# A change to a kernel

A Trainium2 kernel in raw Bass. Each change is traced through the code before it is run; then its result is given, and at the end why.

## The inputs

From the reference program:

~~~python
D_MODEL = 1024
BATCH = 1
SEQ = 256
DEPTH = 1
POOL_WINDOWS = (2, 4, 8, 16)
POOL_GROUPS = len(POOL_WINDOWS)
POOL_GROUP_W = 128
POOL_W = POOL_GROUPS * POOL_GROUP_W
GDN_HEADS = 8
GDN_DK = 128
GDN_DV = 128
GDN_W = GDN_HEADS * GDN_DK
GDN_CONV = 4
GDN_CHUNK = 64
N_BRANCH = 2
IN_SPLITS = (POOL_W,
             POOL_W + 3 * GDN_W,
             POOL_W + 4 * GDN_W,
             POOL_W + 4 * GDN_W + GDN_HEADS,
             POOL_W + 4 * GDN_W + 2 * GDN_HEADS)
IN_W = POOL_W + 4 * GDN_W + 2 * GDN_HEADS + N_BRANCH * D_MODEL
N_EXPERTS = 32
TOP_K = 4
EXPERT_HIDDEN = D_MODEL
SWIGLU_LIMIT = 7.0
SWIGLU_ALPHA = 1.702
MOE_BLOCK = 128
RMS_EPS = 1e-6
ADA_INIT_SCALE = 0.5
kernel_name = "hybrid_pool_gdn_moe_adaln"
_drawn_inputs = setup_inputs
def setup_inputs(seed: int = 0) -> dict:
    key = jax.random.key(seed)
    ks = jax.random.split(key, 26)
    L, D = DEPTH, D_MODEL
    nrm = lambda k, shape: jax.random.normal(k, shape, jnp.float32)
    fan = lambda k, shape, fan_in: nrm(k, shape) * fan_in ** -0.5
    dt = jnp.exp(jax.random.uniform(ks[11], (L, GDN_HEADS), jnp.float32,
                                    minval=math.log(1e-3), maxval=math.log(1e-1)))
    return {
        "x": nrm(ks[0], (BATCH, SEQ, D)),
        "c": nrm(ks[1], (BATCH, D)),
        "ada_w": fan(ks[2], (L, D, 6 * D), D) * ADA_INIT_SCALE,
        "ada_b": 0.01 * nrm(ks[3], (L, 6 * D)),
        "norm_mix_g": 1.0 + 0.05 * nrm(ks[4], (L, D)),
        "norm_ffn_g": 1.0 + 0.05 * nrm(ks[5], (L, D)),
        "w_in": fan(ks[6], (L, D, IN_W), D),
        "conv_w": fan(ks[7], (L, GDN_CONV, 3 * GDN_W), GDN_CONV),
        "pool_w": fan(ks[8], (L, POOL_GROUPS, POOL_GROUP_W, POOL_GROUP_W), POOL_GROUP_W),
        "pool_scale": 1.0 + 0.05 * nrm(ks[9], (L, POOL_W)),
        "a_log": jnp.log(jax.random.uniform(ks[10], (L, GDN_HEADS), jnp.float32, minval=1.0, maxval=16.0)),
        "dt_bias": dt + jnp.log(-jnp.expm1(-dt)),
        "gdn_norm_g": 1.0 + 0.05 * nrm(ks[12], (L, GDN_DV)),
        "w_pool_out": fan(ks[13], (L, POOL_W, D), POOL_W),
        "w_gdn_out": fan(ks[14], (L, GDN_W, D), GDN_W),
        "w_out": fan(ks[15], (L, D, D), D),
        "router_w": fan(ks[16], (L, D, N_EXPERTS), D),
        "router_b": 0.01 * nrm(ks[17], (L, N_EXPERTS)),
        "exp_w1": fan(ks[18], (L, N_EXPERTS, D, 2 * EXPERT_HIDDEN), D),
        "exp_b1": 0.01 * nrm(ks[19], (L, N_EXPERTS, 2 * EXPERT_HIDDEN)),
        "exp_w2": fan(ks[20], (L, N_EXPERTS, EXPERT_HIDDEN, D), EXPERT_HIDDEN),
        "exp_b2": 0.01 * nrm(ks[21], (L, N_EXPERTS, D)),
        "final_norm_g": 1.0 + 0.05 * nrm(ks[22], (D,)),
    }
def setup_inputs(seed=0):
    import zlib
    import numpy as np
    out = dict(_drawn_inputs(seed))
    spreads = {}
    factors = {'ada_b': 3.364,
     'norm_mix_g': 3.447,
     'pool_scale': 5.152,
     'a_log': 3.572,
     'gdn_norm_g': 7.455,
     'router_b': 49.232,
     'exp_b1': 64.0,
     'exp_b2': 64.0,
     'norm_ffn_g': 8.0}
    for name, (base, spread) in spreads.items():
        noise = np.random.default_rng([zlib.crc32(name.encode()), seed]).standard_normal(out[name].shape)
        drawn = base * np.exp(spread * noise) if base else spread * noise
        out[name] = __import__('jax').numpy.asarray(drawn.astype(out[name].dtype))
    for name, factor in factors.items():
        out[name] = (out[name] * factor).astype(out[name].dtype)
    return out
~~~

## The kernel

This version passes the check below. Parts that the changes do not touch are left out, as marked.

~~~python
from contextlib import ExitStack
import numpy as np
import concourse.bass as bass
from concourse import mybir
F32 = mybir.dt.float32
I32 = mybir.dt.int32
U32 = mybir.dt.uint32
ALU = mybir.AluOpType
ACT = mybir.ActivationFunctionType
AX = mybir.AxisListType
P = 128
D = 1024
S = 256
T = S // P
KC = D // P
HEADS = 8
HG = 4
HALF = P // 2
POOL_BANK = (2, 0, 1, 3)
LEVELS = (8, 16, 32, 64)
OCT = 8
WINDOWS = (2, 4, 8, 16)
POOL_W = 512
GDN_W = 1024
TAPS = 4
E = 32
TOPK = 4
SLOTS = 64
# ... lines 29 to 34 stand in the diff
ALPHA = 1.702
COL_POOL = 0
COL_QKV = POOL_W
COL_Z = COL_QKV + 3 * GDN_W
COL_BA = COL_Z + GDN_W
COL_GATE = COL_BA + 2 * HEADS
ROW_C = 0
ROW_ADA_B = 8
ROW_G1 = 56
ROW_G2 = 64
ROW_POOL = 72
ROW_GDN = 76
ROWS = 77
CONST = {}
_at = 0
for _name, _w in (("ident", P), ("ones", P), ("firsts", 1), ("causal", P), ("near", P), ("cross", P), ("strict", P), ("before", P),
                  ("octs", P), ("octs64", HALF), ("lane", OCT), ("off8T", HALF), ("off16T", HALF),
                  ("off32T", HALF), ("iota", S + 1), ("row", 1),
                  ("pick", 63), ("qscale", 1), ("count", len(WINDOWS) * 16), ("expert", E), ("sixteen", 2 * HEADS)):
    CONST[_name] = (_at, _w)
    _at += _w
CONST_W = _at
def constants():
    c = np.zeros((P, CONST_W), np.float32)
    r, q = np.meshgrid(np.arange(P), np.arange(P), indexing="ij")
    near = (r // HALF == q // HALF) & (r <= q)
    def put(name, a):
        o, w = CONST[name]
        c[:, o:o + w] = a
    put("ident", r == q)
    put("ones", 1.0)
    put("firsts", r[:, :1] % 32 == 0)
    put("causal", r <= q)
    put("near", near)
    put("cross", np.where(q < HALF, -1.0 * ((r > q) & (r < HALF)), 1.0 * near))
    put("strict", r > q)
    put("before", r < q)
    rh, qh = r[:, :HALF] % HALF, q[:, :HALF]
    for s in LEVELS[:3]:
        off = (rh // (2 * s) == qh // (2 * s)) & (qh // s % 2 == 1) & (rh // s % 2 == 0)
        put(f"off{s}T", off)
    put("octs", r // OCT == q // OCT)
    put("octs64", rh // OCT == qh // OCT)
    put("lane", r[:, :OCT] % OCT == q[:, :OCT])
    put("iota", np.arange(S + 1))
    e = np.arange(E)[None, :]
    put("expert", (r[:, :E] % SLOTS == e) & (r[:, :E] % SLOTS < E))
    put("row", np.arange(P)[:, None])
    put("sixteen", r[:, :16] % 32 == q[:, :16])
    put("pick", np.arange(63) == 31)
    put("qscale", np.where(np.arange(P) % 32 < HEADS // 4, P, 1)[:, None])
# ... lines 86 to 88 left out
def program(nc, x, c, ada_w, ada_b, norm_mix_g, norm_ffn_g, w_in, conv_w, pool_w, pool_scale, a_log,
            dt_bias, gdn_norm_g, w_pool_out, w_gdn_out, w_out, router_w, router_b, exp_w1, exp_b1,
            exp_w2, exp_b2, final_norm_g, const, out):
    with ExitStack() as ctx:
# ... lines 93 to 121 left out
        mod_dram = nc.dram_tensor("mod_rows_dram", (4, D), F32).ap()
        dealt_dram = nc.dram_tensor("dealt_rows_dram", (2, D), F32).ap()
# ... lines 124 to 128 left out
        ones = const_tile("ones")
# ... lines 130 to 199 left out
        fin_g = take(D)
# ... lines 201 to 216 left out
        bank = [ctx.enter_context(nc.psum_tensor(f"bank{i}", [P, 512], F32)) for i in range(8)]
# ... lines 218 to 236 left out
        landed = [sem(f"landed{i}") for i in range(RING)]
        upper_in = [sem(f"upper_in{i}") for i in range(2)]
        used = [sem(f"used{i}") for i in range(RING)]
# ... lines 240 to 356 left out
        pe_actT = sem("pe_actT")
        act_actT = sem("act_actT")
# ... lines 359 to 368 left out
        def cut(w, lo, n=CW):
            return w[0, :, lo:lo + n].rearrange("(c p) n -> p c n", p=P)
        def slot_as(i, c):
            return ring[:, i, :, :].rearrange("p c n -> p (c n)").rearrange("p (c n) -> p c n", c=c)
# ... lines 373 to 383 left out
        chunks += [("gate1", cut(w_in, COL_GATE + D + CW * i)) for i in range(2)]
# ... lines 385 to 390 left out
        USES = len(chunks) // RING
        assert len(chunks) % RING == 0
        w1_dram = exp_w1.rearrange("l e (p c) n -> (l e) p c n", p=P)
        w2_dram = exp_w2.rearrange("l e (b p h c) n -> (l e) b p h (c n)", b=2, h=2, p=P)
        spare = [store[:, (RING + i) * 4096:(RING + i + 1) * 4096] for i in range(2)]
        def w_slot(n, j, k):
            return ring[:, n % RING, k, j * P:(j + 1) * P]
        block = ctx.enter_context(nc.Block())
        def further_blocks(eng, body):
            eng.wait_ge(vec_route, 1)
            last = eng.value_load(blocks_i[0:1, 2 * P + E:2 * P + E + 1], min_val=E - 2, max_val=MAX_BLOCKS - 2) + 1
            with eng.Fori(1, last) as n:
                body(n)
            return last
        def at_least(eng, sem_, value):
            if not isinstance(value, int) or value > 0:
                eng.wait_ge(sem_, value)
        def expert_of(eng, n):
            return eng.value_load(blocks_i[0:1, bass.ds(n, 1)], min_val=0, max_val=E - 1)
        def first_block_of(eng, e):
            return eng.value_load(blocks_i[0:1, bass.ds(e + (2 * P - 1), 1)], min_val=1, max_val=MAX_BLOCKS - 1)
        def start_of(eng, n):
            return eng.value_load(blocks_i[0:1, bass.ds(n + P, 1)], min_val=0, max_val=S - SLOTS)
        @block.sync
        def _(sp):
            sp.dma_start(rows[ROW_C:ROW_C + 8, :], c.rearrange("b (r n) -> (b r) n", n=P)).then_inc(c_in, 16)
            sp.dma_start(consts[:, 0:2 * P + 1], const[:, 0:2 * P + 1]).then_inc(const_in, 16)
            for t in range(T):
                sp.dma_start(xt[:, t, :], x[0, t * P:(t + 1) * P, :]).then_inc(x_in, 16)
            for n, (kind, src) in enumerate(chunks):
                if n >= RING:
                    sp.wait_ge(used[n % RING], n // RING)
                dst = ring[:, n % RING, :, :]
                if kind in parts_of:
                    dst = slot_as(n % RING, parts_of[kind])
                if n in chunk_no["qkv"][:2]:
                    sp.dma_start(dst[:, 0:4, :], src[:, 0:4, :]).then_inc(upper_in[n - 2], 16)
                else:
                    sp.dma_start(dst, src).then_inc(landed[n % RING], 16)
                if n == RING - 1:
                    for m in chunk_no["qkv"][:2]:
                        sp.dma_start(ring[:, m, 4:8, :], chunks[m][1][:, 4:8, :]).then_inc(landed[m], 16)
                if n == RING - 1:
                    sp.dma_start(consts[:, 2 * P + 1:CONST_W], const[:, 2 * P + 1:CONST_W]).then_inc(tables_in, 16)
            def chunk_of(e, s):
                return w1_dram[e, :, 2 * s:2 * s + 2, :] if s < 4 else w2_dram[e, s - 4]
            def to_ring(e, places, blocks_before):
                for s in places:
                    sp.wait_ge(used[s], blocks_before + USES)
                    if isinstance(e, int) and e in (0, E - 1) and s in (3, 5):
                        sp.dma_start(slot_as(s, 2)[:, 0, :], chunk_of(e, s)[:, 0, :])\
                            .then_inc(hidden_in if s == 3 else last_in, 16)
# ... lines 443 to 450 stand in the diff
                at = slice(i * SLOTS, i * SLOTS + E)
                sp.dma_start(b1_rows[at, :], exp_b1[0][:, i * D:(i + 1) * D]).then_inc(b_in, 16)
                sp.dma_start(b2_rows[at, :], exp_b2[0][:, i * 512:(i + 1) * 512]).then_inc(b_in, 16)
# ... lines 454 to 466 stand in the diff
                cut_ = slice((i % 2) * 512, (i % 2 + 1) * 512)
                sp.wait_ge(vec_out, i + 1)
                sp.dma_start(out[0, (i // 2) * P:(i // 2 + 1) * P, cut_], fin[:, i // 2, cut_]).then_inc(out_done, 16)
            sp.wait_ge(out_done, 16 * 2 * T)
        @block.gpsimd
        def _(pool):
            pool.wait_ge(vec_hT, 1)
            pool.dma_start(pw, pool_w[0].rearrange("g p n -> p g n")).then_inc(early_in, 16)
            for i in range(2):
                pool.dma_start(wba[:, :, 16 * i:16 * i + 16], cut(w_in, COL_BA, 2 * HEADS)).then_inc(early_in, 16)
            pool.dma_start(small[:, 0:8], dt_bias[0].partition_broadcast(P)).then_inc(early_in, 16)
            pool.dma_start(small[:, 8:16], a_log[0].partition_broadcast(P)).then_inc(early_in, 16)
            pool.dma_start(rb[:, :], router_b[0].partition_broadcast(P)).then_inc(early_in, 16)
            pool.dma_start(rw[:, :, :], router_w[0].rearrange("(c p) n -> p c n", p=P)).then_inc(early_in, 16)
            for i in range(8):
                pool.wait_ge(act_silu, i + 1)
                src = qkv[:, 2 * i:2 * i + 2, :].rearrange("p a s -> p (a s)")
                nc.gpsimd.tensor_tensor(sq[:, i, :], src, src, ALU.mult).then_inc(pool_sq, 1)
            pool.wait_ge(vec_modrows, 2)
            for src, row in ((mod_rows, shift_rows), (g2_rows, scale_rows)):
                nc.gpsimd.tensor_copy(row.rearrange("r (c p) -> r p c", c=KC),
                                      src[:, :].rearrange("r (p c) -> r p c", c=KC)).then_inc(pool_dealt, 1)
            pool.wait_ge(pool_dealt, 2)
            pool.dma_start(mod_dram.rearrange("a (b n) -> (a b) n", n=512), mod_rows[:, :]).then_inc(mod_stored, 16)
            for k, row in enumerate((shift_rows, scale_rows)):
                pool.dma_start(dealt_dram[k].rearrange("(c h p) -> h c p", c=KC, h=2),
                               row[2 + 2 * k:4 + 2 * k, :].rearrange("r (c p) -> r c p", c=KC)).then_inc(mod_stored, 16)
            pool.wait_ge(mod_stored, 16 * 3)
            pool.dma_start(gt1_row, mod_dram[0].partition_broadcast(P)).then_inc(mod_stored, 16)
            for g in range(2):
                for t in range(T):
                    pool.wait_ge(vec_l, 2 * g + t + 1)
                    nc.gpsimd.tensor_tensor(oct_diag[:, t], decay[:, t], over_heads(const_tile("octs")),
                                            ALU.mult).then_inc(pool_off, 1)
                for t in range(T):
                    pool.wait_ge(act_decay, 4 * g + 2 + t + 1)
                    nc.gpsimd.tensor_tensor(decayT[:, t], decayT[:, t], over_heads(const_tile("causal")),
                                            ALU.mult).then_inc(pool_decay, 1)
                for i, s in enumerate(LEVELS[:3]):
                    for t in (range(T) if i else (1, 0)):
                        if i:
                            pool.wait_ge(pe_prod, 8 * g + 2 * (i - 1) + t + 1)
                        else:
                            pool.wait_ge(act_lT, 4 * g + 3 - 2 * t)
                        nc.gpsimd.tensor_tensor(off[:, t], lT[:, t], const_tile(f"off{s}T").unsqueeze(1)
                                                .to_broadcast([P, HG, HALF]), ALU.mult).then_inc(pool_off, 1)
            pool.wait_ge(vec_w, 2)
            for b in range(4):
                pool.wait_ge(vec_o, b + 1)
                nc.gpsimd.tensor_tensor(o_sq[:, b, :], o_flat[:, b, :], o_flat[:, b, :], ALU.mult).then_inc(pool_osq, 1)
            pool.wait_ge(mod_rows_in, 16 * 4)
# ... lines 518 to 532 stand in the diff
                          ada_b.rearrange("l (r n) -> (l r) n", n=P)).then_inc(rows_in, 16)
            for j in range(TAPS):
                act.dma_start(conv_rows[24 * j:24 * j + 24, :],
                              conv_w[0, j, :].rearrange("(r n) -> r n", n=P)).then_inc(rows_in, 16)
            for row, src, n in ((ROW_G1, norm_mix_g, 8), (ROW_G2, norm_ffn_g, 8), (ROW_POOL, pool_scale, 4),
                                (ROW_GDN, gdn_norm_g, 1)):
                act.dma_start(rows[row:row + n, :], src.rearrange("l (r n) -> (l r) n", n=P)).then_inc(rows_in, 16)
            act.dma_start(mod_rows[:, :], ada_b[0, 2 * D:6 * D].rearrange("(r n) -> r n", n=512)).then_inc(rows_in, 16)
            for b in range(4):
                act.dma_start(g2_rows[2 * b:2 * b + 2, :],
                              norm_ffn_g[0].rearrange("(r n) -> r n", n=512)).then_inc(rows_in, 16)
            act.wait_ge(pe_c, 1)
            nc.scalar.activation(c_act[:, :], bank[7][:, 0:8], ACT.Silu).then_inc(act_c, 1)
            act.wait_ge(x_in, 16 * T)
            for t in range(T):
                nc.scalar.activation(region_y[:, 4 * t:4 * t + 4, :].rearrange("p c s -> p (c s)"), xt[:, t, :],
                                     ACT.Square, accum_out=stat[:, 0, t:t + 1]).then_inc(act_xsq, 1)
            act.wait_ge(act_xsq, 2)
            act.wait_ge(vec_eps, 1)
            nc.scalar.activation(stat[:, 0, 2:4], stat[:, 0, 0:2], ACT.Sqrt, scale=1.0 / D,
                                 bias=small[:, 16:17]).then_inc(act_xsq, 1)
            for i, n in enumerate(chunk_no["ada"]):
                act.wait_ge(used[n], 1)
                at_least(act, pe_adacol, i // 2)
                nc.scalar.activation(ada_row[i % 2], bank[5][:, :], ACT.Copy).then_inc(act_adarow, 1)
            for i in range(12):
                if i == 11:
                    act.wait_ge(pe_bastrips, 1)
                    nc.scalar.activation(ba_strips, bank[5][:, 0:S], ACT.Copy).then_inc(act_bastrips, 1)
                act.wait_ge(vec_conv, i + 1)
                a = qkv[:, 2 * i:2 * i + 2, :]
                nc.scalar.activation(a, a, ACT.Silu).then_inc(act_silu, 1)
            act.wait_ge(pe_ba, 1)
            act.wait_ge(vec_ba, 1)
            nc.scalar.activation(heads_in[:, BETA], bank[4][:, 0:32].rearrange("p (t n) -> p t n", t=T)[:, :, 0:8],
                                 ACT.Sigmoid).then_inc(act_ba, 1)
            for i in range(4):
                if i == 2:
                    act.wait_ge(vec_ba, 2)
                    nc.scalar.activation(heads_in[:, EMAG], heads_in[:, MAG], ACT.Exp, scale=-1.0)
                    nc.scalar.activation(small[:, 24:32], small[:, 8:16], ACT.Exp).then_inc(act_ba, 1)
                act.wait_ge(pe_pair, 14 + i + 1)
                nc.scalar.activation(region_y[:, 2 * i:2 * i + 2, :], pair((14 + i) % 4),
                                     ACT.Sigmoid).then_inc(act_pair, 1)
            act.wait_ge(pe_ssq, 1)
            nc.scalar.activation(norms, bank[4][:, 0:S], ACT.Sqrt, scale=const_tile("qscale"),
                                 bias=small[:, 17:18]).then_inc(act_norm, 1)
            act.wait_ge(vec_g, 2)
            nc.scalar.activation(heads_in[:, EG:KDF + 1], heads_in[:, EG:KDF + 1], ACT.Exp).then_inc(act_ba, 1)
            def z_copy(i):
                act.wait_ge(pe_z, i + 1)
                nc.scalar.activation(region_z[:, 2 * i:2 * i + 2, :], pair(7), ACT.Silu).then_inc(act_z, 1)
# ... lines 585 to 587 left out
            for g in range(2):
# ... lines 589 to 597 left out
                def lT_copy(t):
                    act.wait_ge(pe_lT, 2 * g + 2 - t)
                    for half in (slice(0, HALF), slice(HALF, P)):
                        ins = nc.scalar.activation(lT[half, t], quad(3)[half, :, half], ACT.Copy)
                    ins.then_inc(act_lT, 1)
# ... lines 603 to 606 left out
                for t in (1, 0):
                    act.wait_ge(pe_nat, 2 * g + 2 - t)
                    for out_, b, what in ((kbg if t else kdec, 3 * t + 1, BEG if t else KDF), (vb, 3 * t + 2, BETA)):
                        for h in range(HG):
                            ins = nc.scalar.activation(out_[:, t, h], quad(b)[:, h], ACT.Copy,
                                                       scale=heads_in[:, what, t, HG * g + h:HG * g + h + 1])
                    ins.then_inc(act_nat2, 1)
# ... lines 614 to 616 left out
                for i, s in enumerate(LEVELS):
                    for t in range(T):
                        act.wait_ge(pe_prod, 8 * g + 2 * i + t + 1)
                        if s < HALF:
                            ins = nc.scalar.activation(off_prod[:, t], half_quad(3 * t + 1), ACT.Copy)
                        else:
                            ins = nc.scalar.activation(off_prod[HALF:P, t], half_quad(3 * t + 1)[HALF:P], ACT.Copy)
                        ins.then_inc(act_prod, 1)
# ... lines 625 to 631 left out
                for h in range(HG):
                    ins = nc.scalar.activation(o_nat[:, g, 1, h], quad(3)[:, h], ACT.Copy,
                                               scale=heads_in[:, EG, 1, HG * g + h:HG * g + h + 1])
                ins.then_inc(act_qs, 1)
# ... lines 636 to 641 left out
            for b in range(4):
                act.wait_ge(vec_ossq, b + 1)
                a = small[:, 32 + HG * b:32 + HG * (b + 1)]
                nc.scalar.activation(a, a, ACT.Sqrt, scale=1.0 / P, bias=small[:, 16:17]).then_inc(act_orms, 1)
# ... lines 646 to 661 left out
            def root(t):
                act.wait_ge(act_x1sq, 2 * t + 2)
                act.wait_ge(vec_x1part, t + 1)
                nc.scalar.activation(small[:, 20 + t:21 + t], stat[:, 1, 2 * t + 1:2 * t + 2], ACT.Sqrt, scale=1.0 / D,
                                     bias=small[:, 18 + t:19 + t]).then_inc(act_x1rms, 1)
# ... lines 667 to 684 left out
            def turned_act(n, b):
                act.wait_ge(pe_actT, 2 * n + b + 1)
                nc.scalar.activation(actT[:, b].rearrange("p c a s -> p (c a s)"), bank[b][:, 0:256],
                                     ACT.Copy).then_inc(act_actT, 1)
# ... lines 689 to 711 left out
            for t in range(T):
# ... lines 713 to 716 left out
                nc.scalar.activation(small[:, 20 + t:21 + t], stat[:, 0, 2 * t + 1:2 * t + 2], ACT.Sqrt, scale=1.0 / D,
                                     bias=small[:, 18 + t:19 + t]).then_inc(act_rms, 1)
        @block.tensor
        def _(pe):
            def arrived(n):
                pe.wait_ge(landed[n % RING], 16 * (n // RING + 1))
# ... lines 723 to 725 left out
            def carry(mm):
                if done_chunk:
                    mm.then_inc(used[done_chunk.pop() % RING], 1)
# ... lines 729 to 735 left out
            def ada_rows(i):
# ... lines 737 to 743 left out
                mm.then_inc(used[n], 1)
# ... lines 745 to 777 left out
            def ada_sum_row(n):
# ... lines 779 to 781 left out
                for half in range(2):
# ... lines 783 to 785 left out
                    mm.then_inc(pe_mod if half else used[slot], 1)
# ... lines 787 to 800 left out
            def first_pairs(i, lo):
                n = chunk_no["qkv"][i // 2]
                for a in range(2):
                    for k in range(lo, lo + 4):
# ... lines 805 to 807 left out
                        if k == lo == 4:
                            carry(mm)
                if lo:
                    mm.then_inc(pe_pair, 1)
            pe.wait_ge(upper_in[0], 16)
# ... lines 813 to 816 left out
            pe.wait_ge(upper_in[1], 16)
# ... lines 818 to 887 left out
            wp = slot_as(n % RING, 4)
# ... lines 889 to 914 left out
            def z_tile(i, a, lo=0, hi=KC):
                n = chunk_no["z"][i // 2]
                j = 2 * (i % 2) + a
                if a == 0 and lo == 0:
                    arrived(n)
                    pe.wait_ge(*((act_z, i) if i else (vec_modrows, 1)))
                for k in range(lo, hi):
                    mm = nc.tensor.matmul(pair(7)[:, a, :], w_slot(n, j, k), hT[:, k, :],
                                          start=(k == 0), stop=(k == KC - 1))
                if a and hi == KC:
# ... lines 925 to 941 left out
            for g in range(2):
                hs = [HG * g + h for h in range(HG)]
                lo, hi = slice(0, HALF), slice(HALF, P)
                for t in range(T):
# ... lines 946 to 960 left out
                    def grow(t):
                        pe.wait_ge(vec_diag, 2 * g + t + 1)
                        nc.tensor.matmul(quad(3 * t)[:, :, hi], ones[hi, :], prod[hi, t, :, hi], start=True, stop=True)
                        nc.tensor.matmul(quad(3 * t)[lo, :, lo], ones[lo, lo], prod[lo, t, :, lo],
                                         start=True, stop=True)
                        nc.tensor.matmul(quad(3 * t)[hi, :, lo], ones[lo, lo], prod[lo, t, :, hi],
# ... lines 967 to 1010 left out
                for t in range(T):
                    pe.wait_ge(vec_inv, 10 * g + t + 1)
                    pe.wait_ge(act_nat2, 2 * g + 2 - t)
                    for h in range(HG):
                        for half in (lo, hi):
# ... lines 1016 to 1018 left out
                for i, s in enumerate(LEVELS):
                    z_tile(2 * g + 1, 1, 2 * i, 2 * i + 2)
                    for t in range(T):
# ... lines 1022 to 1026 left out
                        for h in range(HG):
                            if s < HALF:
                                for half in (lo, hi):
                                    mm = nc.tensor.matmul(half_quad(3 * t + 1)[half, h], off[half, t, h], inv[half, t, h],
                                                          start=True, stop=True)
                            else:
                                mm = nc.tensor.matmul(half_quad(3 * t + 1)[hi, h], lT_cross[lo, t, h], inv[lo, t, h],
                                                      start=True, stop=True)
                        mm.then_inc(pe_prod, 1)
                    for t in range(T):
# ... lines 1037 to 1039 left out
                        if s < HALF:
                            for h in range(HG):
                                for half in (lo,) if 2 * s == HALF else (lo, hi):
                                    nc.tensor.matmul(half_quad(3 * t)[half, h], invT_half[half, t, h],
                                                     off_prod[half, t, h], start=True, stop=True)
                            for h in range(HG):
                                for half in (lo, hi):
                                    mm = nc.tensor.matmul(half_quad(3 * t + 2)[half, h], off_prod[half, t, h],
                                                          invT_half[half, t, h], start=True, stop=True)
                        else:
                            for h in range(HG):
                                mm = nc.tensor.matmul(half_quad(3 * t + 2)[lo, h], off_prod[hi, t, h],
                                                      invT[hi, t, h, hi], start=True, stop=True)
# ... lines 1053 to 1110 left out
            def mix_out(n, lo=0, hi=KC):
                t, h = n // 2, n % 2
                for k in range(lo, hi):
# ... lines 1114 to 1118 left out
                if hi == KC:
# ... lines 1120 to 1160 left out
            for t in range(T):
                mm = nc.tensor.matmul(bank[5][:, t * E:(t + 1) * E], const_tile("before"), mask[:, t, :],
                                      start=True, stop=(t == 0))
                if t:
                    mm = nc.tensor.matmul(bank[5][:, t * E:(t + 1) * E], ones, mask[:, 0, :], start=False, stop=True)
            mm.then_inc(pe_route, 1)
            for t in range(T):
                mm = nc.tensor.matmul(bank[6][0:E, 0:1], mask[:, t, :], ones[:, 0:1], start=(t == 0), stop=(t == 1))
# ... lines 1169 to 1189 left out
            def bias(n):
                pe.wait_ge(act_xT, n + 1)
                pe.wait_ge(vec_onehot, n + 1)
                for h in range(2):
                    for b in range(2):
                        nc.tensor.matmul(bank[b][h * SLOTS:(h + 1) * SLOTS, :], onehot[b * SLOTS:b * SLOTS + E, :],
                                         quads(b1_rows[b * SLOTS:b * SLOTS + E, :], h), start=True, stop=False)
            def hidden(n, q, i, b):
                c = 2 * q + i
                for h in range(2):
                    mm = nc.tensor.matmul(bank[b][h * SLOTS:(h + 1) * SLOTS, :], xT[:, c % 4, c // 4, :],
                                          quads(slot_as(q, 2)[:, i, b * D:(b + 1) * D], h),
# ... lines 1202 to 1205 left out
            def w1_chunk(n, q, e=0, last=False):
                if q < 3:
                    pe.wait_ge(landed[q], 16 * (e + USES + 1))
                    for i in range(2):
                        for b in range(2):
                            mm = hidden(n, q, i, b)
                    mm.then_inc(used[q], 1)
                    return
                pe.wait_ge(hidden_in, halves_in(e))
                if last:
                    for b in range(2):
                        hidden(n, q, 0, b)
                    pe.wait_ge(landed[q], 16 * (e + USES + 1))
                    hidden(n, q, 1, 0).then_inc(pe_hu, 1)
                    hidden(n, q, 1, 1).then_inc(used[q], 1)
                else:
                    pe.wait_ge(landed[q], 16 * (e + USES + 1))
                    for i in range(2):
                        mm = hidden(n, q, i, 0)
                    mm.then_inc(pe_hu, 1)
                    for i in range(2):
                        mm = hidden(n, q, i, 1)
                    mm.then_inc(used[q], 1)
            def w2_chunk(n, b, e, last=False):
                pe.wait_ge(act_actT, 2 * n + b + 1)
                if b:
                    pe.wait_ge(last_in, halves_in(e))
                if not last or not b:
                    pe.wait_ge(landed[4 + b], 16 * (e + USES + 1))
                for h in range(2):
                    if last and b and h:
                        pe.wait_ge(landed[5], 16 * (e + USES + 1))
                    for c in range(2):
                        for o in range(2):
                            lo = c * D + o * 512
                            mm = nc.tensor.matmul(bank[2][o * SLOTS:(o + 1) * SLOTS, :], actT[:, b, c, h, :],
                                                  slot_as(4 + b, 2)[:, h, lo:lo + 512],
                                                  start=(b + h + c == 0), stop=(b + h + c == 3))
                mm.then_inc(used[4 + b], 1)
            def combine(n, last=False):
                pe.wait_ge(vec_y, n + 1)
                pe.wait_ge(act_selT, n + 1)
                for t in range(T):
                    for h in range(2):
                        at = slice(h * SLOTS, (h + 1) * SLOTS)
                        mm = nc.tensor.matmul(bank[4 + 2 * t + h][:, :], wselT[at, t * P:(t + 1) * P], y_nat[at, :],
                                              start=False, stop=last, skip_group_check=True)
                    if last:
                        mm.then_inc(pe_moe, 1)
            def biases_out():
                pe.wait_ge(vec_route, 1)
                pe.wait_ge(vec_b2, 2)
                for t in range(T):
                    for h in range(2):
                        at = slice(h * SLOTS, h * SLOTS + E)
                        nc.tensor.matmul(bank[4 + 2 * t + h][:, :], gatewT[at, t * P:(t + 1) * P], b2_rows[at, :],
                                         start=True, stop=False, skip_group_check=True)
            def turn_sel(n):
                pe.wait_ge(vec_wsel, n + 1)
                for t in range(T):
# ... lines 1266 to 1294 stand in the diff
                turn_act(n, 0)
                keep_warm(2, 3)
                pe.wait_ge(act_selT, n + 1)
                w2_chunk(n, 0, e)
                turn_act(n, 1)
                w2_chunk(n, 1, e, last=True)
            keep_warm(2, 0)
            pe.wait_ge(pool_h2, 1)
            gather(0)
            pe.wait_ge(vec_blocks, 1)
            nc.tensor.matmul(bank[6][:, 32:32 + E], blocks_row, const_tile("causal")[0:E, 0:E],
                             start=True, stop=True).then_inc(pe_route, 1)
            turn_x(0)
            keep_warm(2, 0)
            pe.wait_ge(b_in, 16 * 4)
            bias(0)
            w1_chunk(0, 0)
            pe.wait_ge(vec_blocks, 2)
            for i in range(2):
                mm = nc.tensor.transpose(bank[6][0:1, 64 + i * P:64 + (i + 1) * P], block_cols[:, i:i + 1], ident)
            mm.then_inc(pe_route, 1)
            w1_chunk(0, 1)
            pe.wait_ge(vec_gatew, 1)
            for t in range(T):
                mm = nc.tensor.transpose(bank[2][:, t * P:(t + 1) * P], gatew_twice[:, t, :], ident)
            mm.then_inc(pe_route, 1)
            w1_chunk(0, 2)
# ... lines 1322 to 1328 stand in the diff
        @block.vector
        def _(dve):
            chain = [0]
            def link(*steps):
                for ins in steps:
                    chain[0] += 1
                    ins.then_inc(vec_chain, 1)
                dve.wait_ge(vec_chain, chain[0])
            tt, ts, stt = nc.vector.tensor_tensor, nc.vector.tensor_scalar, nc.vector.scalar_tensor_tensor
            copy, recip = nc.vector.tensor_copy, nc.vector.reciprocal
            nc.vector.memset(small[:, 16:17], EPS).then_inc(vec_eps, 1)
            dve.wait_ge(act_xsq, 3)
            link(recip(stat[:, 0, 2:4], stat[:, 0, 2:4]))
            for t in range(T):
                ts(xt[:, t, :], xt[:, t, :], stat[:, 0, 2 + t:3 + t], None, ALU.mult).then_inc(vec_xn, 1)
            dve.wait_ge(pe_rows, 1)
            copy(cols[:, :], bank[0][:, 0:ROWS]).then_inc(vec_cols, 1)
            copy(conv_cols[:, :, :], bank[0][:, 128:128 + 96].rearrange("p (j b) -> p j b", j=TAPS)).then_inc(vec_cols, 1)
            dve.wait_ge(vec_cols, 2)
            def ada_sums(n, place):
                dve.wait_ge(landed[place % RING], 16 * (place // RING + 1))
                if n > 1:
                    dve.wait_ge(pe_mod, n - 1)
                w = ring[:, place % RING, :, :]
                for k in range(KC):
                    half = ada_sum[:, n % 2, k % 2, :]
                    if k > 1:
                        dve.wait_ge(vec_adastep, KC * n + k - 1)
                        ins = stt(half, w[:, k, :], c_act[:, k:k + 1], half, ALU.mult, ALU.add)
                    else:
                        ins = ts(half, w[:, k, :], c_act[:, k:k + 1], None, ALU.mult)
                    ins.then_inc(vec_adastep, 1)
                dve.wait_ge(vec_adastep, KC * n + KC)
                tt(ada_sum[:, n % 2, 0, :], ada_sum[:, n % 2, 0, :], ada_sum[:, n % 2, 1, :], ALU.add)\
                    .then_inc(vec_ada, 1)
            for half in range(2):
                at = slice(4 * half, 4 * half + 4)
                dve.wait_ge(pe_adacol, half + 1)
                link(tt(mod[:, 0:16].rearrange("p (m f) -> p m f", m=2)[:, :, at],
                        bank[4][:, 8 * half:8 * half + 8].rearrange("p (m f) -> p m f", m=2),
                        cols[:, ROW_ADA_B:ROW_ADA_B + 16].rearrange("p (m f) -> p m f", m=2)[:, :, at], ALU.add))
                link(stt(scale1[:, at], mod[:, 8 + 4 * half:12 + 4 * half], 1.0,
                         cols[:, ROW_G1 + 4 * half:ROW_G1 + 4 * half + 4], ALU.add, ALU.mult))
                dve.wait_ge(pe_xT, half + 1)
                for f in range(4 * half, 4 * half + 4):
                    ins = ts(hT[:, f, :], turned(f), scale1[:, f:f + 1], mod[:, f:f + 1], ALU.mult, ALU.add)
                    ins.then_inc(vec_hT, 1)
            for i in range(12):
                dve.wait_ge(pe_pair, i + 1)
                src = pair(i % 4)
                for j in range(TAPS - 1, -1, -1):
                    shift = TAPS - 1 - j
                    steps = []
                    for a in range(2):
                        f = 2 * i + a
                        w = conv_cols[:, j, f:f + 1]
                        if shift == 0:
                            steps.append(ts(qkv[:, f, :], src[:, a, :], w, None, ALU.mult))
                        else:
                            steps.append(stt(qkv[:, f, shift:S], src[:, a, 0:S - shift], w, qkv[:, f, shift:S],
# ... lines 1389 to 1407 left out
            src, held = u_pool, (pool_a, pool_b)
            for i in range(4):
                dst, w = held[i % 2], 2 ** i
                link(tt(dst[:, i:4, w:S], src[:, i:4, w:S], src[:, i:4, 0:S - w], ALU.add),
                     copy(dst[:, i:4, 0:w], src[:, i:4, 0:w]))
                src = dst
# ... lines 1414 to 1416 left out
            for i, w in enumerate(WINDOWS):
                src = held[i % 2]
                link(tt(pool_b[:, i, 0:16], src[:, i, 0:16], counts[:, i, :], ALU.mult),
                     stt(pool_b[:, i, 16:S], src[:, i, 16:S], 1.0 / w, u_pool[:, i, 16:S], ALU.mult, ALU.subtract))
# ... lines 1421 to 1437 left out
            for i in range(4):
                ins = ts(y_pool[:, i, :], pair(4 + i // 2)[:, i % 2, :], cols[:, ROW_POOL + i:ROW_POOL + i + 1], None,
                         ALU.mult)
            ins.then_inc(vec_ypool, 1)
# ... lines 1442 to 1474 left out
            for g in range(2):
                def head(what, t, h):
                    return heads_in[:, what, t, HG * g + h:HG * g + h + 1]
                lo, hi = slice(0, HALF), slice(HALF, P)
                def heads(what, t):
                    return per_head(heads_in[:, what, t, HG * g:HG * g + HG])
                for t in range(T):
                    for part, at, what in ((lo, lo, GC), (lo, hi, GCX), (hi, hi, GC)):
                        ins = tt(prod[part, t, :, at], ident[part, part].unsqueeze(1).to_broadcast([HALF, HG, HALF]),
                                 heads_in[part, what, t, HG * g:HG * g + HG].unsqueeze(2)
                                 .to_broadcast([HALF, HG, HALF]), ALU.mult)
                    ins.then_inc(vec_diag, 1)
# ... lines 1487 to 1493 left out
                for t in range(T):
                    dve.wait_ge(pe_grow, 2 * g + t + 1)
                    for h in range(HG):
                        ins = ts(decay[:, t, h], quad(3 * t)[:, h], head(GC, t, h), 0.0, ALU.subtract, ALU.max)
                    ins.then_inc(vec_darg, 1)
                for t in range(T):
                    dve.wait_ge(act_decay, 4 * g + t + 1)
                    dve.wait_ge(pe_kk, 2 * g + t + 1)
                    for h in range(HG):
                        ins = stt(decay[:, t, h], quad(3 * t + 1)[:, h], head(BETA, t, h), decay[:, t, h],
                                  ALU.mult, ALU.mult)
                    ins.then_inc(vec_l, 1)
                copy(oct_all, lane.unsqueeze(1).to_broadcast([P, 2 * HG, OCT]))
                for t in range(T):
                    for h in range(HG):
                        ts(decayT[:, t, h, lo], quad(3 * t)[:, h, lo], head(GC, t, h), 0.0, ALU.subtract, ALU.min)
                        ins = ts(decayT[:, t, h, hi], quad(3 * t)[:, h, hi], head(GCX, t, h), 0.0,
                                 ALU.subtract, ALU.min)
                    ins.then_inc(vec_darg, 1)
                if g == 0:
                    dve.wait_ge(act_norm, 1)
                    nc.vector.memset(invT[hi, :, :, lo], 0.0)
# ... lines 1516 to 1536 left out
                if g == 0:
# ... lines 1538 to 1540 left out
                    for k in range(KC):
                        ins = ts(rw[:, k, :], rw[:, k, :], scale2[:, k:k + 1], None, ALU.mult)
                    ins.then_inc(vec_rbias, 1)
                for i, s in enumerate(LEVELS):
                    for t in range(T):
                        dve.wait_ge(vec_inv, 10 * g + 2 * i + t + 1)
                        dve.wait_ge(pe_corr, 8 * g + 2 * i + t + 1)
                        if 2 * s < HALF:
                            tt(inv[:, t], inv[:, t], half_quad(3 * t), ALU.subtract)
                            ins = tt(invT_half[:, t], invT_half[:, t], half_quad(3 * t + 2), ALU.subtract)
                        elif 2 * s == HALF:
                            tt(inv[lo, t], inv[lo, t], half_quad(3 * t)[lo], ALU.subtract)
                            for half in (lo, hi):
                                ins = tt(invT[half, t, :, half], invT_half[half, t], half_quad(3 * t + 2)[half],
                                         ALU.subtract)
                        else:
                            ins = ts(invT[lo, t, :, hi], half_quad(3 * t + 2)[lo], -1.0, None, ALU.mult)
                        ins.then_inc(vec_inv, 1)
# ... lines 1559 to 1596 left out
            def half_of_sum(t):
                dve.wait_ge(act_x1sq, 2 * t + 1)
                ts(small[:, 18 + t:19 + t], stat[:, 1, 2 * t:2 * t + 1], 1.0 / D, EPS, ALU.mult, ALU.add)\
# ... lines 1600 to 1635 left out
            def select(e, start):
                for t in range(T):
                    ins = ts(sel[:, t, :], slots[:, bass.ds(start, SLOTS)],
                             slot_of[:, t, bass.ds(e, 1)], None, ALU.is_equal)
                ins.then_inc(vec_sel, 1)
            def mark(e):
                ts(onehot, ones[:, 0:SLOTS], const_tile("expert")[:, bass.ds(e, 1)], None, ALU.mult)\
# ... lines 1643 to 1653 left out
            ts(blocks_row, ones[0:E, :], counts_e[:, 0:1], None, ALU.mult).then_inc(vec_blocks, 1)
# ... lines 1655 to 1682 left out
            for h in range(2):
                at = slice(h * SLOTS, h * SLOTS + E)
                ins = tt(b2_rows[at, :], b2_rows[at, :], gt2_row[at, :], ALU.mult)
            ins.then_inc(vec_b2, 1)
            dve.wait_ge(pe_route, 5)
            copy(gatewT, bank[2][:, 0:S]).then_inc(vec_b2, 1)
            def gated(n, b):
                at_least(dve, vec_act, 2 * n + b - 1)
                src = bank[b][:, :].rearrange("p (i a) -> p a i", a=2)
                ts(glu[:, b, :], src[:, 0, :], LIMIT, None, ALU.min).then_inc(vec_glu, 1)
                ts(lin[:, b, :], src[:, 1, :], LIMIT, -LIMIT, ALU.min, ALU.max).then_inc(vec_lin, 1)
# ... lines 1694 to 1700 left out
            def serve(n, last=False):
                e, start = (0, 0) if isinstance(n, int) else (expert_of(dve, n), start_of(dve, n))
                if not last:
                    e_next, start_next = expert_of(dve, n + 1), start_of(dve, n + 1)
                at_least(dve, pe_selT, n)
                for t in range(T):
                    ins = ts(wsel[:, t], slots[:, bass.ds(start, SLOTS)].unsqueeze(1).to_broadcast([P, 2, SLOTS]),
                             slot_of[:, t, bass.ds(e, 1)], gatew[:, t, bass.ds(e, 1)], ALU.is_equal, ALU.mult)
                ins.then_inc(vec_wsel, 1)
                dve.wait_ge(pe_gather, n + 1)
                if not last:
                    select(e_next, start_next)
                dve.wait_ge(pe_hu, n + 1)
                gated(n, 0)
                dve.wait_ge(used[3], n + USES + 1)
                gated(n, 1)
                if not last:
                    dve.wait_ge(pe_gather, n + 2)
                    mark(e_next)
                dve.wait_ge(used[5], n + USES + 1)
# ... lines 1721 to 1728 left out
            def half_of_squares(t):
                dve.wait_ge(act_fin, 2 * t + 1)
                ts(small[:, 18 + t:19 + t], stat[:, 0, 2 * t:2 * t + 1], 1.0 / D, EPS, ALU.mult, ALU.add)\
# ... lines 1732 to 1751 left out
_OUT = (1, S, D)
# ... lines 1753 to 1769 left out
~~~

## The check

Each version is built for the chip and then run in the instruction-level simulator with its race detector on. The run must end, and the outputs must be finite and agree with the reference within bounds. A version can fail by a data race, a semaphore race, a deadlock, NaN or inf, wrong values, a read of memory that it has not written, or a refusal by the build. The simulator fills memory that was never written with NaN and refuses most reads of bytes that still belong to an earlier tile. The race detector takes semaphore waits and drains, with what follows from them, as order. Queue order serves between TensorE's matmuls and transposes, except in the row-tile case below; on another engine it does not order a compute instruction's write after an earlier compute instruction's read, whatever the distance. It also counts as data races, when nothing orders them, two engines on one PSUM bank and 32-partition quadrant, reads included; two matmuls from different row tiles of one tiling mode into one bank and quadrant; and two Pool instructions in which different Q7 cores both read or both write the same 16 partitions, the cores being counted from each operand's start partition. A wait on an engine's compute instruction covers its earlier compute instructions. Most reads of SBUF or PSUM bytes last written under another tensor's name are refused, padding included.

## Change 1, to the kernel above

~~~diff
--- before.py
+++ after.py
@@ -29,6 +29,7 @@
 MAX_BLOCKS = E + TOPK * S // SLOTS
 RING = 6
 PLACES = RING + 2
+EARLY = 4
 CW = 512
 EPS = 1e-6
 LIMIT = 7.0
@@ -443,8 +444,8 @@
                         sp.dma_start(slot_as(s, 2)[:, 1, :], chunk_of(e, s)[:, 1, :]).then_inc(landed[s], 16)
                     else:
                         sp.dma_start(slot_as(s, 2), chunk_of(e, s)).then_inc(landed[s], 16)
-            def to_spare(i):
-                sp.dma_start(spare[i].rearrange("p (c n) -> p c n", c=2), chunk_of(1, 4 + i)).then_inc(upper_in[i], 16)
+            def to_spare(e, i):
+                sp.dma_start(spare[i].rearrange("p (c n) -> p c n", c=2), chunk_of(e, 4 + i)).then_inc(upper_in[i], 16)
             to_ring(0, range(6), 0)
             sp.wait_ge(vec_x1, 4)
             for i in range(2):
@@ -454,13 +455,18 @@
             sp.dma_start(fin_g, final_norm_g.partition_broadcast(P)).then_inc(fin_in, 16)
             sp.wait_ge(pe_mo, 4)
             sp.wait_ge(pe_logits, 2)
-            to_spare(0)
+            to_spare(1, 0)
             sp.wait_ge(pool_h2, 1)
             sp.wait_ge(vec_sel, 1)
-            to_spare(1)
+            to_spare(1, 1)
             sp.wait_ge(vec_route, 1)
             to_ring(1, range(4), first_block_of(sp, 1))
-            with sp.Fori(2, E - 1) as e:
+            for e in range(2, EARLY):
+                for i in range(2):
+                    sp.wait_ge(landed[4 + i], 16 * (e + USES))
+                    to_spare(e, i)
+                to_ring(e, range(4), first_block_of(sp, e))
+            with sp.Fori(EARLY, E - 1) as e:
                 to_ring(e, range(6), first_block_of(sp, e))
             to_ring(E - 1, range(6), first_block_of(sp, E - 1))
             for i in range(2 * T):
@@ -518,15 +524,16 @@
             pool.wait_ge(vec_h2, 1)
             nc.gpsimd.tensor_tensor(h2[:, 0, :], h2[:, 0, :], shift_row, ALU.add).then_inc(pool_h2, 1)
             pool.wait_ge(vec_route, 1)
-            before = first_block_of(pool, 1)
-            for i in range(2):
-                pool.wait_ge(upper_in[i], 16 * 2)
-                pool.wait_ge(used[4 + i], before + USES)
-                dst, src = slot_as(4 + i, 1)[:, 0, :], spare[i]
-                nc.gpsimd.tensor_tensor(dst[:, 0:16], src[:, 0:16], ones[:, 0:16], ALU.mult)
-                for lo, hi in ((16, D), (D, 2 * D), (2 * D, 3 * D), (3 * D, 4 * D)):
-                    ins = nc.gpsimd.tensor_copy(dst[:, lo:hi], src[:, lo:hi])
-                ins.then_inc(landed[4 + i], 16)
+            for e in range(1, EARLY):
+                before = first_block_of(pool, e)
+                for i in range(2):
+                    pool.wait_ge(upper_in[i], 16 * (e + 1))
+                    pool.wait_ge(used[4 + i], before + USES)
+                    dst, src = slot_as(4 + i, 1)[:, 0, :], spare[i]
+                    nc.gpsimd.tensor_tensor(dst[:, 0:16], src[:, 0:16], ones[:, 0:16], ALU.mult)
+                    for lo, hi in ((16, D), (D, 2 * D), (2 * D, 3 * D), (3 * D, 4 * D)):
+                        ins = nc.gpsimd.tensor_copy(dst[:, lo:hi], src[:, lo:hi])
+                    ins.then_inc(landed[4 + i], 16)
         @block.scalar
         def _(act):
             act.dma_start(rows[ROW_ADA_B:ROW_ADA_B + 48, :],
@@ -1266,29 +1273,30 @@
                     mm = nc.tensor.transpose(bank[2][:, t * P:(t + 1) * P],
                                              wsel[:, t].rearrange("p a s -> p (a s)"), ident)
                 mm.then_inc(pe_selT, 1)
-            def finish_block(n, e=0):
+            def begin_block(n, e):
+                bias(n)
+                w1_chunk(n, 0, e)
+                w1_chunk(n, 1, e)
+            def finish_block(n, e, e_next):
                 turn_sel(n)
                 turn_act(n, 0)
                 turn_x(n + 1)
                 turn_act(n, 1)
                 pe.wait_ge(act_selT, n + 1)
                 w2_chunk(n, 0, e)
+                begin_block(n + 1, e_next)
                 w2_chunk(n, 1, e)
             def serve(n):
-                e = expert_of(pe, n)
-                bias(n)
-                for q in range(4):
+                e, e_next = expert_of(pe, n), expert_of(pe, n + 1)
+                for q in (2, 3):
                     w1_chunk(n, q, e)
                 gather(n + 1)
                 combine(n - 1)
-                finish_block(n, e)
+                finish_block(n, e, e_next)
             def serve_last(n):
                 e = E - 1
-                bias(n)
-                w1_chunk(n, 0, e)
-                w1_chunk(n, 1, e)
+                w1_chunk(n, 2, e)
                 combine(n - 1)
-                w1_chunk(n, 2, e)
                 turn_sel(n)
                 w1_chunk(n, 3, e, last=True)
                 keep_warm(5, 3)
@@ -1322,7 +1330,7 @@
             w1_chunk(0, 3)
             gather(1)
             biases_out()
-            finish_block(0)
+            finish_block(0, 0, expert_of(pe, 1))
             n_last = further_blocks(pe, serve)
             serve_last(n_last)
             combine(n_last, last=True)
~~~

### Trace

1. The hunks in order.
 - `EARLY = 4` is new.
 - `to_spare(e, i)` takes an expert and touches `spare[i]` and `upper_in[i]`.
 - The sync queue unrolls experts 2 and 3 through the spares, with new waits on `landed[4 + i]`. Its `Fori` now starts at 4.
 - The Pool queue repeats its copy from spare to slots 4 and 5 for experts 1, 2 and 3.
 - The TensorE queue gains `begin_block` (bias, w1 chunks 0 and 1), issued for block n+1 between `w2_chunk(n, 0, e)` and `w2_chunk(n, 1, e)`. `serve` and `serve_last` drop those parts, and `serve_last` runs chunk 2 before `combine`.
 - The call for block 0 passes `expert_of(pe, 1)`.

2. Spare counts. `upper_in[i]` takes 16 from the qkv upper half and 16 from expert 1, which gives 32. Pool at e=1 waits for 16*2 = 32, at e=2 for 48, at e=3 for 64. The sync queue supplies 48 and 64 through `to_spare(2, i)` and `to_spare(3, i)`. Could two DMAs be in flight on one `upper_in`? `to_spare(2, i)` follows `sp.wait_ge(landed[4 + i], 16 * (e + USES))`, which is 16*(USES+2). Expert 0 makes 16*(USES+1), and Pool's expert 1 copy makes the rest. Pool had already passed its wait for 32, so only one DMA fills the count at a time.

3. Is a spare overwritten while Pool reads it? `ins.then_inc(landed[4 + i], 16)` sits on the last of five Pool instructions, and a wait on it covers the earlier ones. The same landed wait therefore orders the overwrite after all the reads. Slot 5 of expert 0 is split, half to `last_in` and half to `landed[5]`, so `landed[5]` still gets 16 for that expert. The formula holds for both slots.

4. Slots 4 and 5. Pool waits `used[4 + i] >= before + USES`, so every block before expert e has released the slot. At e=4 the sync queue's `to_ring(4, range(6), ...)` waits for `used[4] >= first(4) + USES`. That lies behind TensorE's reads of expert 3, themselves behind Pool's increment. Pool's increments and the DMA's are thus ordered on `landed[4]`, and no foreign increment can meet a wait. The Pool operands are all SBUF and keep their start partitions, so the same Q7 core serves the same partitions as before.

5. Can the early begin deadlock with the loads? At e=2 the sync queue waits for expert 1 in slot 5. Pool needs `used[5]` from `w2_chunk(last block of 0, 1)`, which now stands behind `begin_block(first of 1)`. That needs slots 0 and 1 of expert 1, already issued by `to_ring(1, range(4), ...)`. At e=3 the same chain asks for slots 0 and 1 of expert 2, issued at the end of trip e=2. In a middle trip of `Fori`, say e=10, the slot 5 wait stands behind `begin_block(first of 10)`, which needs slots 0 and 1 of expert 10. These come earlier in that same `to_ring`. For e=31 the order of places is the same. No cycle appears.

6. The block loop. Block 0 ends by beginning block 1. `serve(1)` does chunks 2 and 3 and begins block 2. `serve(last-1)` begins block `last`, and `serve_last` starts at chunk 2. Each block has exactly one bias and one pass over each chunk, and `used[s]` still rises once per block. `expert_of(pe, 1)` is evaluated after `biases_out()`, whose `pe.wait_ge(vec_route, 1)` covers `blocks_i`.

7. The operands of the moved bias. `bias(n+1)` waits for `act_xT >= n+2` and `vec_onehot >= n+2`. VectorE does `mark(e_next)` before its wait on `used[5]`, after `pe_gather >= n+2`; `gather(n+1)` comes earlier on TensorE and after `bias(n)`, so `onehot` is neither late nor overwritten early. `turn_x(n+1)` comes after all of block n's `hidden` matmuls, so `xT` is safe too. The ScalarE order for `act_xT` is left out.

8. The banks. Bank 2 holds the open w2 group across `begin_block`, which writes banks 0 and 1. The `start` flags clear only their own bank, as the Trainium skill's PSUM page says, so the sum in bank 2 survives. VectorE's reads of banks 0 and 1 in `gated` precede the products that `turn_act` transposes.

9. Who else reads banks 0 and 1? ScalarE does: `turned_act(n, b)` waits for `pe_actT >= 2n+b+1`, then copies `bank[b][:, 0:256]` into `actT` and raises `act_actT`. `bias(n+1)` writes all of `bank[0]` and `bank[1]` with `start=True`. For bank 0, `w2_chunk(n, 0, e)` has waited for `act_actT >= 2n+1`, so that read is over.

10. For bank 1 the read is over only at `act_actT >= 2n+2`. Before the change that wait, at the head of `w2_chunk(n, 1, e)`, stood before the next block's bias. Now `begin_block(n + 1, e_next)` runs in front of it. With n=0, TensorE has waited for `act_actT >= 1`, `act_selT >= 1`, `act_xT >= 2` and `vec_onehot >= 2`, and the wait for `act_actT >= 2` comes after `bias(1)` has written bank 1. `vec_onehot` stands behind VectorE work that does not wait for `act_actT`.

11. Could `act_xT` or `act_selT` cover it? Either would only if ScalarE issued that copy after `turned_act(n, 1)`. Its body is in lines left out. TensorE's order is turn_sel, turn_act 0, turn_x, turn_act 1. A ScalarE queue serving these in the same order does selT, actT 0, xT, actT 1, so `act_xT >= n+2` is reached before the bank 1 copy. No printed wait closes the gap. TensorE and ScalarE would then share bank 1 in all quadrants with nothing between them, the case the PSUM page describes as `PSUM_COLLISION`, with wrong data for the colliding reader.

12. Weighing. The spare and ring protocol closes in counts, order and liveness, and so does the loop split. The single open place is the write of bank 1 by `bias(n+1)` against ScalarE's read in `turned_act(n, 1)`, whose guard was left behind in `w2_chunk(n, 1, e)`. It would be met first at block 0 going into block 1, on any timing, since the detector goes by order. The forecast is a data race on PSUM bank 1, with the unseen ScalarE order as the remaining chance of a pass.

Verdict before the run: it fails with a data race (chance of passing: 32 in 100).

### Result

The version failed with a data race.

~~~text
PsumBankConflict: PSUM bank conflict (core 0): PE WRITE(bank1) and the earlier Activation READ(bank1) both use PSUM bank 1, partitions 0-31, and nothing orders them: the earlier instruction is Activation instruction #165 and engine PE is only synchronized with Activation instructions through #164.
Prior Instruction I-743 : ACT Activation wait:S[pe_actT]>=2 out=[dt.float32@work_set+2496:[[9728, 128], [1, 256]]] in=[dt.float32@bank1_set:[[512, 128], [1, 256]], 0, 1, 0] func=ActivationFunctionType.Copy  update:S[act_actT]++1
Current Instruction I-2506 :  PE Matmult out=[dt.float32@bank1_set:[[512, 64], [1, 512]]] in=[dt.float32@work_set+627904:[[9728, 32], [8, 128], [1, 4]], dt.float32@work_set+623232:[[9728, 32], [1, 64]]] start_tensor_calc=True stop_tensor_calc=False tile_size=(32, 64) tile_position=(64, 0) 
~~~

## Trying a fix

Step 10 names this fault. The `Matmult` at `tile_position=(64, 0)` is `bias(1)` for `b = 1`; Activation #165, with `S[pe_actT]>=2`, is `turned_act(0, 1)`. A wait for `act_actT >= 2n+2` must precede `begin_block(n + 1, e_next)`.

~~~diff
--- before.py
+++ after.py
@@ -1285,4 +1285,5 @@
                 pe.wait_ge(act_selT, n + 1)
                 w2_chunk(n, 0, e)
+                pe.wait_ge(act_actT, 2 * n + 2)
                 begin_block(n + 1, e_next)
                 w2_chunk(n, 1, e)
~~~

The wait puts `turned_act(n, 1)` before the first write of bank 1 in every block, while `w2_chunk(n, 1, e)` still follows the early begin. Its supplier needs only `turn_act(n, 1)`, already issued, so no cycle is expected. The next `act_actT` increment needs a later transpose and cannot disturb the count. What remains is a hidden fault in the later spare trips or in left-out ScalarE lines; a pass is likelier. Chance of passing: 86 in 100.

The patched version passed the check.

The run confirms that the wait for `act_actT` closes the race in the simulator; the patched version was not run on a chip. It cures the fault and keeps the early begin. It gives up overlapping the bank 1 copy with the first bank 0 matmul of `bias(n + 1)`; a wait inside `bias`, before its first `b = 1` matmul, would keep that. "Its supplier needs only `turn_act(n, 1)`": `turned_act(n, 1)` also stands behind earlier ScalarE work.

## Why change 1 failed

The bank rule comes from the check and from the PSUM page of the Trainium skill: a TensorE write beside a ScalarE read of one bank and quadrant raises `PSUM_COLLISION` and mostly corrupts the read. Before the change, the wait that opens `w2_chunk(n, 1, e)` stood ahead of the next bias. A chip would be harmed whenever the two overlap; the write could also destroy the values before they are copied.

The trace in hindsight. The forecast was right, and by the true cause. Step 10 decided it.

Step 11 guessed the ScalarE order, selT, actT 0, xT, actT 1, from left-out lines. The message agrees with its conclusion: the bank 1 copy is #165 and TensorE's waits reach #164. Step 10's words on `vec_onehot` and step 8's on `turn_act` also rest partly on lines not printed.

The patched version, which adds only the missing wait, settles for the simulator the doubts closed in steps 2 to 7 about spares, ring counts, liveness and operands.

To carry over. When PSUM writes are moved ahead of a semaphore wait, list each bank and quadrant those writes touch and check that some wait still orders them, directly or through other waits, after every other engine's earlier access there.
